# A change to a kernel

A Trainium2 kernel in Tile. Each change is traced through the code before it is run; then its result is given, and at the end why.

## The inputs

From the reference program:

~~~python
D_MODEL = 2048
BATCH = 1
SEQ = 256
DEPTH = 1
BLK = 128
EPS = 1e-6
NEG = -1e30
TINY = 1e-30
FORCE = 1e4
A_DILATIONS = (1, 4, 16)
A_WINDOWS = (128, 512, 2048)
A_GROUPS = 3
A_HEADS = 4
A_HD = 128
B_HEADS = 16
B_KV = 2
B_REP = B_HEADS // B_KV
B_HD = 64
CMP_LEN = 32
CMP_STRIDE = 16
CMP_HIDDEN = 128
SLC_LEN = 64
N_SEL = 16
WIN = 512
N_BRANCH = 2
X_HEADS = 4
X_HD = 128
N_MEM = 256
PEER_HEADS = 8
PEER_DK = 256
N_KEYS = 128
N_EXPERTS = N_KEYS * N_KEYS
PEER_TOPK = 16
PEER_V_SCALE = 0.25
A_QKV_COLS = 3 * A_GROUPS * A_HEADS * A_HD
B_Q_COLS = B_HEADS * B_HD
B_KV_COLS = 3 * 2 * B_KV * B_HD
B_GATE_COLS = B_HEADS * 3
MERGE_COLS = N_BRANCH * D_MODEL
IN_COLS = A_QKV_COLS + B_Q_COLS + B_KV_COLS + B_GATE_COLS + MERGE_COLS
SPLITS = [A_QKV_COLS, A_QKV_COLS + B_Q_COLS, A_QKV_COLS + B_Q_COLS + B_KV_COLS, A_QKV_COLS + B_Q_COLS + B_KV_COLS + B_GATE_COLS]
kernel_name = 'hybrid_dilated_nsa_peer_block'
_drawn_inputs = setup_inputs
def setup_inputs(seed: int = 0) -> dict:
    key = jax.random.key(seed)
    ks = jax.random.split(key, 25)
    L, D = DEPTH, D_MODEL
    def nrm(k, shape, scale):
        return jax.random.normal(k, shape, jnp.float32) * scale
    def gain(k, shape):
        return 1.0 + 0.01 * jax.random.normal(k, shape, jnp.float32)
    return {
        'x': nrm(ks[0], (BATCH, SEQ, D), 1.0),
        'mem': nrm(ks[1], (BATCH, N_MEM, D), 1.0),
        'norm_mix': gain(ks[2], (L, D)),
        'w_in': nrm(ks[3], (L, D, IN_COLS), D ** -0.5),
        'w_cmp_k1': nrm(ks[4], (L, CMP_LEN * B_HD, CMP_HIDDEN), (CMP_LEN * B_HD) ** -0.5),
        'w_cmp_k2': nrm(ks[5], (L, CMP_HIDDEN, B_HD), CMP_HIDDEN ** -0.5),
        'pe_cmp_k': nrm(ks[6], (L, CMP_LEN, B_HD), 0.1),
        'w_cmp_v1': nrm(ks[7], (L, CMP_LEN * B_HD, CMP_HIDDEN), (CMP_LEN * B_HD) ** -0.5),
        'w_cmp_v2': nrm(ks[8], (L, CMP_HIDDEN, B_HD), CMP_HIDDEN ** -0.5),
        'pe_cmp_v': nrm(ks[9], (L, CMP_LEN, B_HD), 0.1),
        'w_up_a': nrm(ks[10], (L, A_HEADS * A_HD, D), (A_HEADS * A_HD) ** -0.5),
        'w_up_b': nrm(ks[11], (L, B_HEADS * B_HD, D), (B_HEADS * B_HD) ** -0.5),
        'w_out': nrm(ks[12], (L, D, D), D ** -0.5),
        'norm_x': gain(ks[13], (L, D)),
        'norm_mem': gain(ks[14], (L, D)),
        'w_xq': nrm(ks[15], (L, D, X_HEADS * X_HD), D ** -0.5),
        'w_xkv': nrm(ks[16], (L, D, 2 * X_HEADS * X_HD), D ** -0.5),
        'w_xo': nrm(ks[17], (L, X_HEADS * X_HD, D), (X_HEADS * X_HD) ** -0.5),
        'norm_ffn': gain(ks[18], (L, D)),
        'w_pq': nrm(ks[19], (L, D, PEER_HEADS * PEER_DK), D ** -0.5),
        'sub_keys1': nrm(ks[20], (L, N_KEYS, PEER_DK // 2), (PEER_DK // 2) ** -0.5),
        'sub_keys2': nrm(ks[21], (L, N_KEYS, PEER_DK // 2), (PEER_DK // 2) ** -0.5),
        'expert_u': nrm(ks[22], (L, N_EXPERTS, D), D ** -0.5),
        'expert_v': nrm(ks[23], (L, N_EXPERTS, D), PEER_V_SCALE),
        'norm_final': gain(ks[24], (D,)),
    }
def setup_inputs(seed=0):
    import zlib
    import numpy as np
    out = dict(_drawn_inputs(seed))
    spreads = {}
    factors = {'norm_mix': 5.828,
     'pe_cmp_k': 8.0,
     'norm_x': 8.0,
     'norm_mem': 8.0,
     'norm_ffn': 34.336,
     'norm_final': 32.179}
    for name, (base, spread) in spreads.items():
        noise = np.random.default_rng([zlib.crc32(name.encode()), seed]).standard_normal(out[name].shape)
        drawn = base * np.exp(spread * noise) if base else spread * noise
        out[name] = __import__('jax').numpy.asarray(drawn.astype(out[name].dtype))
    for name, factor in factors.items():
        out[name] = (out[name] * factor).astype(out[name].dtype)
    return out
~~~

## The kernel

This version passes the check below. Parts that the changes do not touch are left out, as marked.

~~~python
from contextlib import ExitStack, contextmanager
import numpy as np
import concourse.bacc as _bacc
import concourse.bass as bass
import concourse.tile as tile
from concourse import mybir
from concourse.bass_utils import run_bass_kernel_spmd
F32 = mybir.dt.float32
R = mybir.dt.float32r
U32 = mybir.dt.uint32
AF = mybir.ActivationFunctionType
ALU = mybir.AluOpType
AX = mybir.AxisListType
PSUM = bass.MemoryType.PSUM
D = 2048
T = 256
KT = D // 128
EPS = 1e-6
NEG = -1e30
TINY = 1e-30
DIL = (1, 4, 16)
XSCALE = 128.0 ** -0.5
BSCALE = 0.125
# ... lines 24 to 34 stand in the diff
class Banks:
    def __init__(self, pool, tags):
        self.pool, self.tags, self.n = pool, tags, 0
    def tile(self, shape, dt, name):
        self.n += 1
        return self.pool.tile(shape, dt, name=name, tag=self.tags[(self.n - 1) % len(self.tags)])
def drain(gen):
    for _ in gen:
        pass
def setup(tc, I, out):
    c = Ctx()
    c.tc, c.nc, c.I, c.out = tc, tc.nc, I, out
    nc = c.nc
    c.guards = []
    def pool(name, bufs=1, space=None, side=None):
        kw = {}
        if space is not None:
            kw["space"] = space
        if side is not None:
            kw["side"] = side
        g = tc.tile_pool(name=name, bufs=bufs, **kw)
# ... lines 56 to 58 left out
    c.g_raw, c.rawp = pool("raw", 3)
    c.g_hl, c.hlp = pool("hl", 4)
    c.g_rp, c.rp = pool("rp")
    c.g_pp, c.pp = pool("ps", 1, PSUM)
    c.pj = Banks(c.pp, ["b0", "b1", "b2", "b3"])
    c.rfree = [f"rp{i}" for i in range(8)]
    c.bg = []
    c.n_tick, c.rate = 0, 1
    c.ident = c.cp.tile([128, 128], F32, name="ident")
    nc.gpsimd.dma_start(c.ident[:], I["cst"][:, 0:128])
    c.gains = c.cp.tile([128, 4, KT], F32, name="gains")
    nc.scalar.dma_start(c.gains[:], I["gains"])
    c.iota = c.cp.tile([128, 128], F32, name="iota")
    nc.gpsimd.dma_start(c.iota[:], I["cst"][:, 128:256])
# ... lines 73 to 75 left out
def rpage(c, shape, name):
    tag = c.rfree.pop(0)
    t = c.rp.tile(shape, R, name=name, tag=tag)
    return t, tag
def tick(c):
    c.n_tick += c.rate
    if c.n_tick < 1:
        return
    c.n_tick -= 1
    for g in list(c.bg):
        try:
            with c.tc.issue_after(c.last_sub):
                next(g)
            return
        except StopIteration:
            c.bg.remove(g)
def pipeline(items):
    depth = max(len(i) for i in items)
    for t in range(len(items) + depth - 1):
        for s in reversed(range(depth)):
            i = t - s
            if 0 <= i < len(items) and s < len(items[i]):
                items[i][s]()
        yield
def finish_bg(c):
    while c.bg:
        drain(c.bg.pop(0))
def split_unit(c, src, cols=512, raw=None, hl=None):
    nc = c.nc
    if raw is None:
        raw = c.rawp.tile([128, 2, 512], F32, name="raw", tag="raw")
    nc.sync.dma_start(raw[:, :, :cols], src)
    res = []
    for k in range(2):
# ... lines 110 to 114 left out
        nc.scalar.copy(h[:, :cols], raw[:, k, :cols])
        c.last_sub = nc.vector.tensor_sub(l[:, :cols], raw[:, k, :cols], h[:, :cols].bitcast(F32)).ins
        res.append((h, l))
    return res
def proj_tok(c, unit, nk, X, evac, cols=512):
    nc = c.nc
    ps = [c.pj.tile([128, 512], F32, name="pj") for _ in range(2)]
    for u in range(nk // 2):
        parts = split_unit(c, unit(u), cols)
        for k in range(2):
            kt = 2 * u + k
            h, l = parts[k]
            xh, xl = X(kt)
            for hf in range(2):
                s = slice(hf * 128, hf * 128 + 128)
# ... lines 130 to 133 left out
        tick(c)
    for hf in range(2):
        evac(hf, ps[hf])
def first_x(c, X):
    c.xz = c.cp.tile([128, 512], R, name="xz")
    c.nc.scalar.copy(c.xz[:, 0:256], X(0)[0].bitcast(F32))
    c.nc.scalar.activation(c.xz[:, 256:512], c.ident[:, 0:1].to_broadcast([128, 256]), AF.Copy, scale=0.0)
def proj_col(c, unit, nk, X, evac, step, pre=None):
    nc = c.nc
    ps = [c.pj.tile([128, 2, 256], F32, name="pj") for _ in range(2)]
    for u in range(nk // 2):
        if pre is not None:
            pre(u)
        parts = split_unit(c, unit(u))
        for k in range(2):
            kt = 2 * u + k
            h, l = parts[k]
            xh, xl = X(kt)
            for j in range(4):
                s = slice(j * 128, j * 128 + 128)
# ... lines 154 to 164 left out
def sumsq(c, ss, hf, nb, x, tmp):
    nc = c.nc
    if hf == 0:
        nc.scalar.activation(tmp[:, 0, :], x, AF.Square, accum_out=ss[:, hf, nb:nb + 1])
    else:
        nc.vector.scalar_tensor_tensor(tmp[:, 1, :], x, 1.0, x, ALU.mult, ALU.mult,
                                       accum_out=ss[:, hf, nb:nb + 1])
def rstd_of(c, ss, name):
    nc = c.nc
    ms = c.cp.tile([128, 2], F32, name=name + "_ms", tag="ms", bufs=2)
    rs = c.cp.tile([128, 2], F32, name=name + "_rs", tag="rs", bufs=2)
    nc.vector.reduce_sum(ms[:], ss[:], axis=AX.X)
    nc.vector.tensor_scalar(ms[:], ms[:], 1.0 / D, EPS, ALU.mult, ALU.add)
    nc.gpsimd.tensor_tensor(rs[:], ms[:], c.mhalf[:], op=ALU.pow)
    return rs
def rstd_row(c, rs, psp, pstag, name):
    nc = c.nc
    ps = psp.tile([128, 512], F32, name=pstag)
    for hf in range(2):
        nc.tensor.matmul(ps[:, hf * 128:hf * 128 + 128], rs[:, hf:hf + 1].to_broadcast([128, 128]), c.ident[:],
                         start=True, stop=True)
    row = c.cp.tile([128, 256], F32, name=name, tag="rsrow", bufs=2)
    nc.scalar.copy(row[:], ps[:, 0:256])
    return row
@contextmanager
def tc_after(c, insts):
    with ExitStack() as st:
        for i in insts:
            st.enter_context(c.tc.issue_after(i))
        yield
def new_ss(c, name):
    return c.cp.tile([128, 2, 4], F32, name=name, tag="ss", bufs=2)
def gain_T(c, src, dst, gi, nb, psp, pstag, qs=(0, 1)):
    nc = c.nc
    for q in qs:
        ps = psp.tile([128, 2, 256], F32, name=pstag)
        for k in range(2):
            o = (q * 2 + k) * 128
            for hf in range(2):
                nc.tensor.transpose(ps[:, k, hf * 128:hf * 128 + 128], src(hf)[:, o:o + 128], c.ident[:])
# ... lines 205 to 214 left out
def phase1(c):
    nc, I, pool = c.nc, c.I, c.pool
    c.g_p1, p1 = pool("p1")
    c.g_pr, pr = pool("pr", side="right")
    free = [(p1, f"pg{i}") for i in range(21)] + [(pr, f"pr{i}") for i in range(8)]
    def page(shape, name, dt=F32):
        p, tag = free.pop(0)
        return p.tile(shape, dt, name=name, tag=tag), (p, tag)
    scp, trp, pvp = Banks(c.pp, ["s0", "s1"]), Banks(c.pp, ["tr"]), Banks(c.pp, ["pv"])
    cst = I["cst"]
    tmp, tmp_s = page([128, 2, 512], "sqtmp")
    xs = [page([128, 2, 512], f"x{nb}") for nb in range(4)]
    for nb in range(4):
        for hf in range(2):
# ... lines 229 to 231 left out
    N = lambda kt: (nT[kt // 4][0][0][:, kt % 4, :], nT[kt // 4][1][0][:, kt % 4, :])
    xsrc = lambda hf, nb: xs[nb][0][:, hf, :]
    ss = new_ss(c, "ss0")
    for nb in range(4):
        last = gain_T(c, lambda hf, nb=nb: xsrc(hf, nb), N, 0, nb, c.pj, "pj")
    with tc_after(c, last):
        for nb in range(4):
# ... lines 239 to 243 left out
    tk = lambda: tick(c)
# ... lines 245 to 248 left out
    free.extend(s for _, s in xs)
# ... lines 250 to 270 left out
        for _ in range(6):
            yield
        for nb in range(4):
# ... lines 274 to 281 left out
        for nb in range(4):
# ... lines 283 to 300 left out
    free.extend(s for _, s in mem)
    attA, attB = pool("att", 2, side="right")
    ya = [page([128, 4, 256], "yah", R), page([128, 4, 256], "yal", R)]
    def item_a(hf, h, sh):
# ... lines 305 to 309 left out
        def scores():
            banks = [scp.tile([128, 2, 256], F32, name="sc") for _ in range(2)]
            sc = [banks[g // 2][:, g % 2, :nk] for g in range(3)]
            for g in range(3):
                nc.tensor.matmul(sc[g], aq[g][0][:, h, q0:q0 + 128], ak[g][0][:, h, 0:nk],
                                 start=True, stop=True)
            S = v["S"] = attB.tile([128, 4, 256], F32, name="S")
            st = v["st"] = attB.tile([128, 8], F32, name="st", bufs=4)
            for g in range(3):
                nc.vector.scalar_tensor_tensor(S[:, g, :nk], dmask[:, g, c0:], -A_SLOPES[g * 4 + h] / XSCALE,
                                               sc[g], ALU.mult, ALU.add)
            nc.vector.reduce_max(st[:, 0:1], S[:, 0:3, :nk], axis=AX.XY)
            nc.vector.tensor_scalar_mul(st[:, 1:2], st[:, 0:1], -XSCALE)
# ... lines 323 to 327 left out
        def flip():
            PT = v["PT"] = attB.tile([128, 8, 128], F32, name="PT")
            for i0 in range(0, len(pairs), 4):
                grp = pairs[i0:i0 + 4]
                tr = trp.tile([128, 4, 128], F32, name="tr")
# ... lines 333 to 335 left out
        def values():
            if h == 0:
                sh["pv"] = pvp.tile([128, 4, 128], F32, name="pv")
                sh["O"] = attB.tile([128, 4, 128], F32, name="O", bufs=1)
            pv = sh["pv"]
# ... lines 341 to 344 left out
        def out_t():
            tr = trp.tile([128, 4, 128], F32, name="tr")
# ... lines 347 to 352 left out
        for hf in range(2):
# ... lines 354 to 356 left out
        free.extend(s for _, s in aq + ak + av)
        yield
    c.bg.append(attn_a())
    c.rate = 0.5
# ... lines 361 to 376 left out
    def compress():
# ... lines 378 to 387 left out
        for which in range(2):
            w2s.append(attB.tile([128, 128], F32, name="w2"))
            nc.gpsimd.dma_start(w2s[-1][:], I["w2"][which])
            pes.append(attB.tile([128, 16], F32, name="pe"))
            nc.gpsimd.dma_start(pes[-1][:], I["pe"][which])
        yield
        for which in range(2):
            w1 = w1s[which]
            ps = trp.tile([128, 512], F32, name="tr")
            nc.tensor.matmul(ps[:, 0:256], perm[:], kvT[:, which, :], start=True, stop=True)
            X, X_s = page([128, 16, 32], "X")
# ... lines 399 to 410 left out
            hp = pvp.tile([128, 512], F32, name="pv")
# ... lines 412 to 436 left out
    def item_c(hf, sh):
        q0 = hf * 128
        v = {}
        def scores():
            cs = trp.tile([128, 16, 16], F32, name="tr")
            for r in range(8):
                nc.tensor.matmul(cs[:, 2 * r:2 * r + 2, :].rearrange("p a b -> p (a b)"),
                                 bq[r // 4][0][:, r % 4, q0:q0 + 128], kc[:], start=True, stop=True)
            Sc = v["Sc"] = attB.tile([128, 16, 16], F32, name="Sc", bufs=1)
            st = v["st"] = attB.tile([128, 2, 16], F32, name="cst16")
            nc.vector.scalar_tensor_tensor(Sc[:].rearrange("p a b -> p (a b)"), cs[:].rearrange("p a b -> p (a b)"),
                                           BSCALE, cmask[:, 128 + hf * 256:384 + hf * 256], ALU.mult, ALU.add)
            nc.vector.reduce_max(st[:, 0, :], Sc[:], axis=AX.X)
            nc.vector.tensor_sub(Sc[:], Sc[:], st[:, 0, :][:, :, None].to_broadcast([128, 16, 16]))
# ... lines 451 to 463 left out
            ct = trp.tile([128, 2, 128], F32, name="tr")
# ... lines 465 to 469 left out
    def item_b(hf, r, sh):
# ... lines 471 to 475 left out
        def scores():
            sc = [scp.tile([128, 2, 256], F32, name="sc") for _ in range(2)]
            for g in range(2):
                p = slice(g * 64, g * 64 + 64)
                for br in range(2):
                    nc.tensor.matmul(sc[g][:, br, :nk], bq[r // 4][0][p, r % 4, q0:q0 + 128],
                                     kvT[p, 2 + br, 0:nk], start=True, stop=True)
            S = v["S"] = attB.tile([128, 4, 256], F32, name="S")
            st = v["st"] = attB.tile([128, 4, 4], F32, name="stb")
            for g in range(2):
                nc.vector.scalar_tensor_tensor(
                    S[:, 2 * g:2 * g + 2, :nk], dmask[:, 3, c0:][:, None, :].to_broadcast([128, 2, nk]),
                    -B_SLOPES[g * 8 + r] / BSCALE, sc[g][:, :, :nk], ALU.mult, ALU.add)
            nc.vector.reduce_max(st[:, 0, :], S[:, :, :nk], axis=AX.X)
            nc.vector.tensor_scalar_mul(st[:, 1, :], st[:, 0, :], -BSCALE)
# ... lines 491 to 502 left out
        def flip():
            PT = v["PT"] = attB.tile([128, 8, 128], F32, name="PT")
            for i0 in range(0, len(pairs), 4):
                tr = trp.tile([128, 4, 128], F32, name="tr")
# ... lines 507 to 509 left out
        def values():
            if r % 4 == 0:
                sh["pv"] = pvp.tile([128, 4, 128], F32, name="pv")
            pv = sh["pv"]
# ... lines 514 to 526 left out
        c.rate = 0.5
        items = []
        for hf in range(2):
# ... lines 530 to 534 left out
    c.rate = 1
    mgen = {}
    for b in range(8):
        t = page([128, 2, 512], f"mg{b}")
        mg.append(t)
        def ev(hf, ps, t=t):
# ... lines 541 to 543 left out
    free.extend([s for _, s in bq] + [kvT_s, vtok_s, dmask_s, cmask_s])
# ... lines 545 to 550 left out
    xr = [page([128, 2, 512], f"xr{nb}") for nb in range(4)]
    for nb in range(4):
        nc.gpsimd.dma_start(xr[nb][0][:], I["x"][:, nb * 512:nb * 512 + 512].rearrange("(h p) f -> p h f", p=128))
# ... lines 554 to 561 left out
    def mix_T(nb):
        ga = mg[nb][0]
        for q in range(2):
            ps = trp.tile([128, 2, 256], F32, name="tr")
            for k in range(2):
                for hf in range(2):
                    o = (2 * q + k) * 128
                    nc.tensor.transpose(ps[:, k, hf * 128:hf * 128 + 128], ga[:, hf, o:o + 128], c.ident[:])
            split_ps(c, mx[nb][0][0][:, 2 * q:2 * q + 2, :], mx[nb][1][0][:, 2 * q:2 * q + 2, :], ps[:])
    for nb in range(4):
        ga, gb = mg[nb][0], mg[4 + nb][0]
        proj_tok(c, lambda u, b=nb: I["w_up_a"][b, u], 4, YA, gate_ev(ga))
        if nb:
            mix_T(nb - 1)
        proj_tok(c, lambda u, b=nb: I["w_up_b"][b, u], 8, YB, gate_ev(gb))
        for hf in range(2):
# ... lines 578 to 582 left out
    xk, xk_s = page([128, 4, 256], "xk")
    def last_mix():
        yield
        mix_T(3)
    c.rate = 1
    c.bg.append(last_mix())
    first_x(c, M)
    proj_col(c, lambda u: I["w_xkv"][0, u], KT, M, to_cols(xk, norm_m["row"]), tk)
    finish_bg(c)
    free.extend(s for _, s in mg + ya + yb)
    xv, xv_s = page([128, 2, 512], "xv")
    xq, xq_s = page([128, 4, 256], "xq")
    xn = [(page([128, 4, 256], f"xnh{i}", R), page([128, 4, 256], f"xnl{i}", R)) for i in range(4)]
# ... lines 596 to 599 left out
    for nb in range(4):
        proj_tok(c, lambda u, b=nb: I["w_out"][b, u], KT, MX, add_ev(xr[nb][0]))
        def x_T(nb=nb):
            gain_T(c, lambda hf: hsrc(hf, nb), XN, 1, nb, trp, "tr")
            if nb == 0:
                first_x(c, XN)
            for hf in range(2):
                sumsq(c, ssx, hf, nb, hsrc(hf, nb), tmp)
            if nb == 3:
                norm_x["rs"] = rstd_of(c, ssx, "nx")
                norm_x["row"] = rstd_row(c, norm_x["rs"], trp, "tr", "rowx")
# ... lines 611 to 614 left out
    def last_x():
        yield
        x_T()
    c.bg.append(last_x())
    xqp = []
    proj_col(c, lambda u: I["w_xq"][0, u], KT, XN, lambda i, ps: xqp.append(ps), tk)
# ... lines 621 to 626 left out
    for hf in range(2):
        q0 = hf * 128
        sc = [scp.tile([128, 2, 256], F32, name="sc") for _ in range(2)]
        for h in range(4):
            nc.tensor.matmul(sc[h // 2][:, h % 2, :], xq[:, h, q0:q0 + 128], xk[:, h, :], start=True, stop=True)
        S = attB.tile([128, 4, 256], F32, name="S")
        st = attB.tile([128, 4, 4], F32, name="stb")
        for i in range(2):
            nc.vector.reduce_max(st[:, 0, 2 * i:2 * i + 2], sc[i][:], axis=AX.X)
        nc.vector.tensor_scalar_mul(st[:, 1, :], st[:, 0, :], -XSCALE)
        for h in range(4):
            nc.scalar.activation(S[:, h, :], sc[h // 2][:, h % 2, :], AF.Exp, bias=st[:, 1, h:h + 1], scale=XSCALE,
                                 accum_out=st[:, 2, h:h + 1])
        nc.vector.reciprocal(st[:, 3, :], st[:, 2, :])
        xatt.append((S, st))
    proj_tok(c, lambda u: I["w_xkv"][1, u], KT, M, to_tok(xv, norm_m["rs"]))
    for hf in range(2):
# ... lines 644 to 646 left out
        for i0 in range(2):
            tr = trp.tile([128, 4, 128], F32, name="tr")
            for i in range(4):
                h, mt = 2 * i0 + i // 2, i % 2
                nc.tensor.transpose(tr[:, i, :], S[:, h, mt * 128:mt * 128 + 128], c.ident[:])
            (nc.scalar.copy if i0 else nc.vector.tensor_copy)(PT[:, 4 * i0:4 * i0 + 4, :], tr[:])
        pv = c.pj.tile([128, 4, 128], F32, name="pv")
        O = attB.tile([128, 4, 128], F32, name="O")
        for h in range(4):
            for mt in range(2):
                nc.tensor.matmul(pv[:, h, :], PT[:, 2 * h + mt, :], xv[:, mt, h * 128:h * 128 + 128],
                                 start=mt == 0, stop=mt == 1)
            if h % 2:
                nc.scalar.activation(O[:, h, :], pv[:, h, :], AF.Copy, scale=st[:, 3, h:h + 1])
            else:
                nc.vector.tensor_scalar_mul(O[:, h, :], pv[:, h, :], st[:, 3, h:h + 1])
        xatt[hf] = O
    for hf in range(2):
        q0 = hf * 128
        tr = Banks(c.pp, [("tr", "pv")[hf]]).tile([128, 4, 128], F32, name="tr")
        for h in range(4):
            nc.tensor.transpose(tr[:, h, :], xatt[hf][:, h, :], c.ident[:])
        split_ps(c, xo[0][0][:, :, q0:q0 + 128], xo[1][0][:, :, q0:q0 + 128], tr[:])
# ... lines 670 to 674 left out
    def f_T(nb):
        gain_T(c, lambda hf: hsrc(hf, nb), c.FN, 3, nb, trp, "tr")
        if nb == 0:
            first_x(c, c.FN)
        for hf in range(2):
            sumsq(c, ssf, hf, nb, hsrc(hf, nb), tmp)
        nc.sync.dma_start(c.h3[:, nb * 512:nb * 512 + 512].rearrange("(h p) f -> p h f", p=128), xr[nb][0][:])
    def last_f():
        yield
        f_T(3)
        c.rsf = rstd_of(c, ssf, "nf")
        c.rowf = rstd_row(c, c.rsf, trp, "tr", "rowf")
    for nb in range(4):
        proj_tok(c, lambda u, b=nb: I["w_xo"][b, u], 4, XO, add_ev(xr[nb][0]))
        if nb < 3:
            f_T(nb)
    c.rfree += [xo[0][1], xo[1][1]]
    fT += [rpage(c, [128, 2, 2, 256], f"f{i}") for i in (6, 7)]
    c.bg.append(last_f())
    c.pq0 = []
    proj_col(c, lambda u: I["w_pq"][0, u], KT, c.FN, lambda i, ps: c.pq0.append(ps), tk)
    finish_bg(c)
    attX.__exit__(None, None, None)
    for g in (c.g_p1, c.g_pr):
        g.__exit__(None, None, None)
def phase2(c):
    nc, I, pool = c.nc, c.I, c.pool
    g_s2, sp = pool("s2")
    g_ga, gap = pool("ga")
    g_w, wp = pool("wt")
    wta = wp.tile([128, NE1, NA], F32, name="wta")
    flat = wta[:].rearrange("p e n -> p (e n)")
    g_q, qp = pool("rt", side="right")
    skp, gpp = Banks(c.pp, ["s0", "s1"]), Banks(c.pp, ["tr", "pv"])
    up = Banks(c.pp, ["b0", "b1", "b2", "b3", "tr", "pv"])
    eT = [sp.tile([128, NA], F32, name=f"eT{i}") for i in range(3)]
    state = {"E": 0, "N": 0, "wtb": None}
    selm = sp.tile([128, SELW], F32, name="selm")
    nc.gpsimd.dma_start(selm[:], I["sel"])
    grp = []
    o = 0
    for gi, (t0, n, k) in enumerate(GROUPS):
        cc = 128 // k
        grp.append({"t0": t0, "n": n, "k": k, "cc": cc, "mask": selm[:, o:o + k], "sum": selm[:, o + k:o + k + 128],
                    "idx": sp.tile([128, cc], U32, name=f"idx{gi}"), "gate": sp.tile([128, cc], F32, name=f"gate{gi}"),
                    "a": sp.tile([128, cc], F32, name=f"a{gi}"), "rs": sp.tile([128, 1], F32, name=f"rs{gi}")})
        o += k + 128
    identr = qp.tile([128, 128], R, name="identr")
    nc.scalar.copy(identr[:], c.ident[:])
    sk = qp.tile([128, 2, 128], F32, name="sk")
    nc.gpsimd.dma_start(sk[:], I["sub_keys"])
    rep = qp.tile([128, len(GROUPS), 128], F32, name="rep")
    nc.gpsimd.dma_start(rep[:], I["rep"])
    for gi, g in enumerate(grp):
        g["rep"] = rep[:, gi, :]
    v = qp.tile([128, 2, 16, 16], F32, name="v")
    ix = qp.tile([128, 2, 16, 16], U32, name="ix")
# ... lines 732 to 818 stand in the diff
            nc.tensor.transpose(ps[:], ef[:, i, :], c.ident[:])
            nc.scalar.copy(eT[i][:, hf * 128:hf * 128 + na], ps[:, 0:na])
        yield
    def paced(ins):
        c.tc.add_manual_dep(ins.ins, c.last_sub.name, SYNC, reason="pace")
    def rows(g):
        x = g["x"] = gap.tile([128, D], F32, name="gx", tag="gx", bufs=2)
        gn = gap.tile([128, D], F32, name="ga", tag="ga", bufs=GA)
        for k in range(g["k"]):
            paced(nc.gpsimd.dma_start(x[k * g["n"]:(k + 1) * g["n"], :], c.h3[g["t0"]:g["t0"] + g["n"], :]))
        paced(nc.gpsimd.dma_start(gn[:], I["norm_ffn"].to_broadcast([128, D])))
        return lambda: nc.vector.scalar_tensor_tensor(x[:], x[:], g["rs"][:], gn[:], ALU.mult, ALU.mult)
    def fetch(g, i, table, use):
        t = gap.tile([128, D], F32, name="ga", tag="ga", bufs=GA)
        paced(nc.gpsimd.indirect_dma_start(out=t[:], out_offset=None, in_=table,
                                           in_offset=bass.IndirectOffsetOnAxis(ap=g["idx"][:, i:i + 1], axis=0)))
        return lambda: use(g, i, t)
    def dot(g, i, t):
        nc.vector.scalar_tensor_tensor(t[:], t[:], 1.0, g["x"][:], ALU.mult, ALU.mult, accum_out=g["a"][:, i:i + 1])
        if i == g["cc"] - 1:
            nc.scalar.activation(g["a"][:], g["a"][:], AF.Gelu_apprx_tanh)
            nc.vector.tensor_mul(g["a"][:], g["a"][:], g["gate"][:])
    def add(g, i, t):
        if i == 0:
            if g is grp[0]:
                g["acc"] = gap.tile([128, D], F32, name="acc", tag="gx", bufs=2)[:]
            else:
                o = 6144 + D * (grp.index(g) - 1)
                g["acc"] = flat[:, o:o + D]
            nc.vector.tensor_scalar_mul(g["acc"], t[:], g["a"][:, 0:1])
        else:
            nc.vector.scalar_tensor_tensor(g["acc"], t[:], g["a"][:, i:i + 1], g["acc"], ALU.mult, ALU.add)
    steps = []
    for g in grp:
        steps.append(lambda g=g: rows(g))
# ... lines 854 to 859 stand in the diff
            wait.append(st())
            if len(wait) == GA:
                wait.pop(0)()
            yield
        for w in wait:
            w()
    gq = []
    def gtick():
        state["unit"] = state.get("unit", 0) + 1
        if not gq:
            return
        if "rate" not in state:
            state["rate"] = len(steps) / (504 - state["unit"])
            state["g"] = 0.0
        state["g"] += state["rate"]
        while state["g"] >= 1 and gq:
            state["g"] -= 1
            drainstep()
    def drainstep():
        try:
            next(gq[0])
        except StopIteration:
            gq.pop(0)
    def spread():
# ... lines 884 to 890 stand in the diff
            for j in range(4):
                n = n0 + j
                oh1 = sp.tile([128, 128], F32, name="oh1", bufs=6)
                oh2 = sp.tile([128, 128], F32, name="oh2", bufs=6)
                nc.vector.tensor_scalar(oh1[:], c.iota[:], eT[0][:, n:n + 1], None, ALU.is_equal)
                nc.vector.tensor_scalar(oh2[:], c.iota[:], eT[1][:, n:n + 1], eT[2][:, n:n + 1],
                                        ALU.is_equal, ALU.mult)
                nc.tensor.matmul(gp[:, j, :], oh1[:], oh2[:], start=True, stop=True)
            gv = gp[:].rearrange("p n e -> p e n")
            ns = slice(n0, n0 + 4)
            Ea, Eb = min(state["E"], NE1), max(state["E"] - NE1, 0)
            if Ea:
                nc.vector.tensor_mul(wta[:, :Ea, ns], wta[:, :Ea, ns], gv[:, :Ea, :])
            if Ea < NE1:
                nc.scalar.copy(wta[:, Ea:, ns], gv[:, Ea:NE1, :])
            if Eb:
                nc.vector.tensor_mul(wtb[:, :Eb, ns], wtb[:, :Eb, ns], gv[:, NE1:NE1 + Eb, :])
            if Eb < 128 - NE1:
                nc.scalar.copy(wtb[:, Eb:, ns], gv[:, NE1 + Eb:, :])
# ... lines 910 to 917 stand in the diff
        if b:
            res = []
            proj_col(c, lambda u, b=b: I["w_pq"][b, u], KT, c.FN, lambda i, ps: res.append(ps), tk)
        for i in range(2):
# ... lines 922 to 937 stand in the diff
                ps = skp.tile([128, 3, NA], F32, name="sc")
                for k in range(n):
                    for i in range(2):
                        nc.tensor.matmul(ps[:, k, :], identr[:], c.FN(k0 + k)[i][:, 0:NA], start=i == 0 and k == 0,
# ... lines 942 to 953 stand in the diff
        t = p.tile([128, 2, 512], F32, name="raw", tag=tag)
        nc.sync.dma_start(t[:], src)
        return t
    c.rate = 2
    for b in range(32):
# ... lines 959 to 965 stand in the diff
                if b == 0:
                    nc.scalar.copy(x, wta[:, kt, :])
                    x = wta[:, kt, :]
                for j in range(4):
                    c.last_sub = nc.tensor.matmul(ps[j][:, 0:NA], raw[:, k, j * 128:j * 128 + 128], x,
                                                  start=kt == 0, stop=kt == KT - 1).ins
            for _ in range(2 if c.rate > 1 else 1):
                tick(c)
            gtick()
        while e0 >= NE1 and state["wtb"] is None:
            tick(c)
        Nd = state["N"]
        for j in range(4):
            e = e0 + j
            wt = wta[:, e, :] if e < NE1 else state["wtb"][:, e - NE1, :]
            if Nd:
                gl = sp.tile([128, NA], F32, name="gl", bufs=3)
                nc.scalar.activation(gl[:, :Nd], ps[j][:, :Nd], AF.Gelu_apprx_tanh)
                nc.vector.tensor_mul(wt[:, :Nd], wt[:, :Nd], gl[:, :Nd])
            if Nd < NA:
                nc.scalar.activation(wt[:, Nd:], ps[j][:, Nd:NA], AF.Gelu_apprx_tanh)
        state["E"] = e0 + 4
    finish_bg(c)
    order = [up.tags[(up.n + i) % 6] for i in range(6)]
    tags, spare = ["tr", "pv"] + order[:4], order[4:]
    yt = [c.pp.tile([128, 512], F32, name=f"y_{t}", tag=t) for t in tags]
# ... lines 992 to 997 stand in the diff
        c.last_sub = nc.tensor.matmul(o, raw[:, d // 4 % 2, d % 4 * 128:d % 4 * 128 + 128], wt,
                                      start=e == 0 and d % 3 == 0, stop=e == 127, skip_group_check=True).ins
    kept = {}
    for e in range(128):
        for u in range(2):
            raw = load(I["v"][e, u])
            for d in range(8 * u, 8 * u + 8):
                if e < 126:
                    mm(e, d, raw)
                else:
                    kept[e, d] = raw
            gtick()
        if e == 44:
            for nb in range(4):
                nc.gpsimd.dma_start(hres[nb], c.h3[:, nb * 512:nb * 512 + 512].rearrange("(h p) f -> p h f", p=128))
            for i in range(2):
                nc.gpsimd.dma_start(gb[i], I["norm_final"][:, i * 1024:i * 1024 + 1024].to_broadcast([128, 1024])
                                    .rearrange("p (a b) -> p a b", a=2))
    while gq:
        drainstep()
    ysb = [c.hlp.tile([128, 512], F32, name="ysb", tag="wh") for i in range(4)]
    ysb += [c.hlp.tile([128, 512], F32, name="ysb", tag="wl") for i in range(2)]
    sq = c.rawp.tile([128, 2, 512], F32, name="sq", tag="raw")
    fin = c.cp.tile([128, 2, 8], F32, name="fin")
    ss, rs = [fin[:, hf, 0:4] for hf in range(2)], [fin[:, hf, 5:6] for hf in range(2)]
    n1 = NA - 128
    def close(i):
        ds = range(3 * i, min(3 * i + 3, KT))
        for d in ds:
            for e in (126, 127):
                mm(e, d, kept[e, d])
        w = len(ds) * NA
        (nc.scalar.copy if i % 2 else nc.vector.tensor_copy)(ysb[i][:, 0:w], yt[i][:, 0:w])
    def turn(nb):
        zt = (spare, tags[0:2], tags[2:4], spare)[nb]
        z = [c.pp.tile([128, 512], F32, name=f"z{h}", tag=zt[h]) for h in range(2)]
# ... lines 1034 to 1048 stand in the diff
        nc.vector.reduce_sum(ms, ss[hf], axis=AX.X)
        nc.vector.tensor_scalar(ms, ms, 1.0 / D, EPS, ALU.mult, ALU.add)
        nc.gpsimd.tensor_tensor(rs[hf], ms, c.mhalf[:, 0:1], op=ALU.pow)
    def norm(hf, nb):
        x = hres[nb][:, hf, :]
        if nb == 0:
            nc.scalar.activation(x, x, AF.Copy, scale=rs[hf])
            nc.gpsimd.tensor_mul(x, x, gb[0][:, 0, :])
        else:
            nc.vector.scalar_tensor_tensor(x, x, rs[hf], gb[nb // 2][:, nb % 2, :], ALU.mult, ALU.mult)
    def store(hf, nb):
        nc.sync.dma_start(c.out[0, hf * 128:hf * 128 + 128, nb * 512:nb * 512 + 512], hres[nb][:, hf, :])
    close(0)
    close(1)
    turn(0)
    close(2)
    turn(1)
    close(3)
# ... lines 1067 to 1070 left out
    for hf in range(2):
        stat(hf)
    for hf in range(2):
        for nb in (0, 1, 2, 3):
            norm(hf, nb)
    for hf in range(2):
        for nb in (1, 2, 3, 0):
            store(hf, nb)
    for g in (g_w, g_ga, g_s2, state["g2"]):
        g.__exit__(None, None, None)
def build(tc, I, out):
    c = setup(tc, I, out)
# ... lines 1083 to 1088 left out
def units(w, nb, cols=512):
    k = w.shape[0]
    return np.ascontiguousarray(w.reshape(k // 256, 2, 128, nb, cols).transpose(3, 0, 2, 1, 4))
def constants():
# ... lines 1093 to 1098 left out
    for i, dil in enumerate(DIL):
# ... lines 1100 to 1102 left out
    for hf in range(2):
# ... lines 1104 to 1112 left out
def selections():
    row, cols = np.arange(128), []
    for t0, n, k in GROUPS:
        cols.append((row[:, None] // n) == np.arange(k)[None, :])
        cols.append((row[:, None] % n) + t0 - 128 == row[None, :])
    rep = [row[:, None] == t0 - 128 + row[None, :] % n for t0, n, _ in GROUPS]
    return np.concatenate(cols, 1).astype(np.float32), np.stack(rep, 1).astype(np.float32)
def pack(inp):
# ... lines 1121 to 1151 left out
    a["sel"], a["rep"] = selections()
    a["norm_final"] = np.ascontiguousarray(f("norm_final")[None, :])
    return a
def kernel(**inputs):
    nc = _bacc.Bacc("TRN2", target_bir_lowering=False, num_devices=1)
    arrays = pack(inputs)
    I = {k: nc.dram_tensor(f"in_{k}_dram", v.shape, mybir.dt.from_np(v.dtype), kind="ExternalInput").ap()
         for k, v in arrays.items()}
    out = nc.dram_tensor("out_0_dram", [1, T, D], F32, kind="ExternalOutput").ap()
    with tile.TileContext(nc) as tc:
        build(tc, I, out)
    r = run_bass_kernel_spmd(nc, [{f"in_{k}_dram": v for k, v in arrays.items()}], core_ids=[0])
    return r.results[0]["out_0_dram"]
~~~

## The check

Each version is built for the chip and then run in the instruction-level simulator with its race detector on. The run must end, and the outputs must be finite and agree with the reference within bounds. A version can fail by a data race, a semaphore race, a deadlock, NaN or inf, wrong values, a read of memory that it has not written, or a refusal by the build. The simulator fills memory that was never written with NaN and refuses most reads of bytes that still belong to an earlier tile. Tile gives a tile its slot at its first write; tiles of one tag take their slots in the order in which the code first writes them, while other ready work may be reordered; a deadlock over slots is found when the kernel is built.

## Change 1, to the kernel above

~~~diff
--- before.py
+++ after.py
@@ -24,11 +24,13 @@
 A_SLOPES = [float(np.float32(2.0 ** (-8.0 * (i + 1) / 12))) for i in range(12)]
 B_SLOPES = [float(np.float32(2.0 ** (-8.0 * (i + 1) / 16))) for i in range(16)]
 ROW_NAMES = ("norm_mix", "norm_x", "norm_mem", "norm_ffn")
-NA = 168
-GROUPS = ((192, 64, 2), (176, 16, 8), (168, 8, 16))
+NA = 160
+GROUPS = ((192, 64, 2), (160, 32, 4))
 SELW = sum(k + 128 for _, _, k in GROUPS)
-NE1 = 79
+NE1 = 76
+NPF = 7
 GA = 3
+LAG = 6
 SYNC = mybir.DependencyInfo(mybir.DependencyClass.Sync, mybir.DependencyReason.DATA)
 class Ctx:
     pass
@@ -732,87 +734,83 @@
     ixf = qp.tile([128, 2, 16, 16], F32, name="ixf")
     vs = qp.tile([128, 2, 8, 16], F32, name="vs")
     ci = qp.tile([128, 2, 8, 16], U32, name="ci")
+    cands = {}
     def top16(vals, idx, src, tmp):
         nc.vector.max(vals[:, 0:8], src)
         nc.vector.max_index(idx[:, 0:8], vals[:, 0:8], src)
         nc.vector.match_replace(tmp, vals[:, 0:8], src, -3.0e38)
         nc.vector.max(vals[:, 8:16], tmp)
         nc.vector.max_index(idx[:, 8:16], vals[:, 8:16], tmp)
-    def route_keys(b, sb):
-        for hf in (1, 0):
-            for j in range(4):
-                a = 4 * b + j
-                tmp = qp.tile([128, 256], F32, name="tmp", bufs=2)
-                top16(v[:, hf, a, :], ix[:, hf, a, :], sb[:, hf, j, :], tmp[:, 0:128])
-                yield
-    def route_sums(hf):
-        def item(h):
-            w = {}
-            def sums():
-                w["c"] = qp.tile([128, 16, 16], F32, name="cand", bufs=2)
-                nc.gpsimd.tensor_tensor(w["c"][:], v[:, hf, 2 * h, :][:, :, None].to_broadcast([128, 16, 16]),
+    efs = [qp.tile([128, 4, 128], F32, name=f"ef{hf}") for hf in range(2)]
+    def route(b, hf, sb):
+        for j in range(4):
+            a = 4 * b + j
+            tmp = qp.tile([128, 256], F32, name="tmp", bufs=2)
+            top16(v[:, hf, a, :], ix[:, hf, a, :], sb[:, j, :], tmp[:, 0:128])
+            if j % 2:
+                h = a // 2
+                cand = qp.tile([128, 16, 16], F32, name="cand", bufs=2)
+                nc.gpsimd.tensor_tensor(cand[:], v[:, hf, 2 * h, :][:, :, None].to_broadcast([128, 16, 16]),
                                         v[:, hf, 2 * h + 1, :][:, None, :].to_broadcast([128, 16, 16]), op=ALU.add)
-            def best():
-                tmp = qp.tile([128, 256], F32, name="tmp", bufs=2)
-                top16(vs[:, hf, h, :], ci[:, hf, h, :], w["c"][:].rearrange("p a b -> p (a b)"), tmp[:])
-            return [sums, best]
-        yield from pipeline([item(h) for h in range(8)])
+                cands[h, hf] = cand
+            yield
+        nc.vector.tensor_copy(ixf[:, hf, 4 * b:4 * b + 4, :], ix[:, hf, 4 * b:4 * b + 4, :])
+        for h in (2 * b, 2 * b + 1):
+            tmp = qp.tile([128, 256], F32, name="tmp", bufs=2)
+            top16(vs[:, hf, h, :], ci[:, hf, h, :], cands.pop((h, hf))[:].rearrange("p a b -> p (a b)"), tmp[:])
+            yield
+        cif = ci[:, hf, 2 * b:2 * b + 2, :].rearrange("p b c -> p (b c)")
+        for s in range(2):
+            iu = qp.tile([128, 32], U32, name="iu", bufs=2)
+            fl = qp.tile([128, 32], F32, name="fl", bufs=2)
+            if s == 0:
+                nc.vector.tensor_single_scalar(iu[:], cif, 4, op=ALU.logical_shift_right)
+            else:
+                nc.vector.tensor_single_scalar(iu[:], cif, 15, op=ALU.bitwise_and)
+            nc.vector.tensor_copy(fl[:], iu[:])
+            eq = qp.tile([128, 32, 16], F32, name="eq", bufs=2)
+            nc.vector.tensor_tensor(eq[:], fl[:][:, :, None].to_broadcast([128, 32, 16]),
+                                    c.iota[:, 0:16][:, None, :].to_broadcast([128, 32, 16]), op=ALU.is_equal)
+            for k in range(2):
+                h = 2 * b + k
+                nc.vector.tensor_tensor(eq[:, 16 * k:16 * k + 16, :], eq[:, 16 * k:16 * k + 16, :],
+                                        ixf[:, hf, 2 * h + s, :][:, None, :].to_broadcast([128, 16, 16]), op=ALU.mult)
+            nc.vector.reduce_sum(efs[hf][:, s, b * 32:b * 32 + 32], eq[:], axis=AX.X)
+            yield
     def assign(hf):
-        nc.vector.tensor_copy(ixf[:, hf].rearrange("p b c -> p (b c)"), ix[:, hf].rearrange("p b c -> p (b c)"))
-        ef = qp.tile([128, 4, 128], F32, name="ef", bufs=1)
+        ef = efs[hf]
         gs = qp.tile([128, 2, 8], F32, name="gs")
         g3 = ef[:, 2, :].rearrange("p (a c) -> p a c", c=16)
         v3 = vs[:, hf, :, :]
         nc.vector.tensor_sub(g3, v3, v3[:, :, 0:1].to_broadcast([128, 8, 16]))
         nc.scalar.activation(g3, g3, AF.Exp)
+        if hf == 1:
+            nc.vector.scalar_tensor_tensor(ef[:, 3, :], ef[:, 0, :], 128.0, ef[:, 1, :], ALU.mult, ALU.add)
         yield
         nc.vector.reduce_sum(gs[:, 0, :], g3, axis=AX.X)
         nc.vector.reciprocal(gs[:, 1, :], gs[:, 0, :])
         nc.vector.tensor_mul(g3, g3, gs[:, 1, :][:, :, None].to_broadcast([128, 8, 16]))
-        fl = []
-        for s in range(2):
-            iu = qp.tile([128, 128], U32, name="iu")
-            fl.append(qp.tile([128, 128], F32, name=f"fl{s}"))
-            cif = ci[:, hf].rearrange("p b c -> p (b c)")
-            if s == 0:
-                nc.vector.tensor_single_scalar(iu[:], cif, 4, op=ALU.logical_shift_right)
-            else:
-                nc.vector.tensor_single_scalar(iu[:], cif, 15, op=ALU.bitwise_and)
-            nc.vector.tensor_copy(fl[s][:], iu[:])
-        yield
-        for s in range(2):
-            for h4 in range(4):
-                eq = qp.tile([128, 32, 16], F32, name="eq", bufs=2)
-                nc.vector.tensor_tensor(eq[:], fl[s][:, h4 * 32:h4 * 32 + 32][:, :, None].to_broadcast([128, 32, 16]),
-                                        c.iota[:, 0:16][:, None, :].to_broadcast([128, 32, 16]), op=ALU.is_equal)
-                for k in range(2):
-                    h = 2 * h4 + k
-                    nc.vector.tensor_tensor(eq[:, 16 * k:16 * k + 16, :], eq[:, 16 * k:16 * k + 16, :],
-                                            ixf[:, hf, 2 * h + s, :][:, None, :].to_broadcast([128, 16, 16]), op=ALU.mult)
-                nc.vector.reduce_sum(ef[:, s, h4 * 32:h4 * 32 + 32], eq[:], axis=AX.X)
-                yield
-        if hf == 1:
-            nc.vector.scalar_tensor_tensor(ef[:, 3, :], ef[:, 0, :], 128.0, ef[:, 1, :], ALU.mult, ALU.add)
-            for g in grp:
-                k, cc = g["k"], g["cc"]
-                pr = skp.tile([128, 1], F32, name="sc")
-                nc.tensor.matmul(pr[:], g["rep"], c.rsf[:, 1:2], start=True, stop=True)
-                nc.scalar.copy(g["rs"][:], pr[:])
-                ps = skp.tile([128, 2, 128], F32, name="sc")
-                nc.tensor.matmul(ps[:].rearrange("p a b -> p (a b)"),
-                                 g["rep"],
-                                 ef[:, 2:4, :].rearrange("p a b -> p (a b)"), start=True, stop=True)
-                for i in range(2):
-                    m = qp.tile([128, k, cc], F32, name="gm", bufs=1)
-                    nc.vector.tensor_tensor(m[:], ps[:, i, :].rearrange("p (k c) -> p k c", k=k),
-                                            g["mask"][:, :, None].to_broadcast([128, k, cc]), op=ALU.mult)
-                    if i == 0:
-                        nc.vector.reduce_sum(g["gate"][:], m[:].rearrange("p k c -> p c k"), axis=AX.X)
-                    else:
-                        r = qp.tile([128, cc], F32, name="gr", bufs=1)
-                        nc.vector.reduce_sum(r[:], m[:].rearrange("p k c -> p c k"), axis=AX.X)
-                        nc.vector.tensor_copy(g["idx"][:], r[:])
-                yield
+        for _ in range(LAG):
+            yield
+        for g in grp if hf == 1 else ():
+            k, cc = g["k"], g["cc"]
+            pr = skp.tile([128, 1], F32, name="sc")
+            nc.tensor.matmul(pr[:], g["rep"], c.rsf[:, 1:2], start=True, stop=True)
+            nc.scalar.copy(g["rs"][:], pr[:])
+            ps = skp.tile([128, 2, 128], F32, name="sc")
+            nc.tensor.matmul(ps[:].rearrange("p a b -> p (a b)"), g["rep"],
+                             ef[:, 2:4, :].rearrange("p a b -> p (a b)"), start=True, stop=True)
+            for i in range(2):
+                m = qp.tile([128, k, cc], F32, name="gm", bufs=1)
+                nc.vector.tensor_tensor(m[:], ps[:, i, :].rearrange("p (k c) -> p k c", k=k),
+                                        g["mask"][:, :, None].to_broadcast([128, k, cc]), op=ALU.mult)
+                if i == 0:
+                    nc.vector.reduce_sum(g["gate"][:], m[:].rearrange("p k c -> p c k"), axis=AX.X)
+                else:
+                    r = qp.tile([128, cc], F32, name="gr", bufs=1)
+                    nc.vector.reduce_sum(r[:], m[:].rearrange("p k c -> p c k"), axis=AX.X)
+                    nc.vector.tensor_copy(g["idx"][:], r[:])
+            yield
         na = min(128, NA - 128 * hf)
         for i in range(3):
             ps = skp.tile([128, 128], F32, name="sc")
@@ -854,6 +852,19 @@
         steps += [lambda g=g, i=i: fetch(g, i, I["ur"], dot) for i in range(g["cc"])]
     for g in grp:
         steps += [lambda g=g, i=i: fetch(g, i, I["vr"], add) for i in range(g["cc"])]
+    steps.insert(len(steps) - grp[1]["cc"] + 8, lambda: fold(grp[0]))
+    def fold(g):
+        for nb in range(4):
+            z = c.pp.tile([128, 512], F32, name="zf", tag=state["spare"][nb % 2])
+            r = share_sums(g, z, nb)
+            x = state["hres"][nb][r, 1, :]
+            nc.vector.tensor_add(x, x, z[r, :])
+        return lambda: None
+    def share_sums(g, z, nb):
+        r = slice(g["t0"] - 128, g["t0"] - 128 + g["n"])
+        nc.tensor.matmul(z[r, :], g["sum"][:, r], g["acc"][:, nb * 512:nb * 512 + 512], start=True, stop=True,
+                         skip_group_check=True)
+        return r
     def gathered():
         wait = []
         for st in steps:
@@ -884,7 +895,7 @@
         g_q.__exit__(None, None, None)
         state["g2"], wbp = pool("wtb", side="right")
         wtb = state["wtb"] = wbp.tile([128, 128 - NE1, NA], F32, name="wtb")
-        c.rate = 0.5
+        c.rate = (NA // 4 + 1) / (236 - state["unit"])
         up.tags = ["b0", "b1", "b2", "b3", "s0", "s1"]
         for n0 in range(0, NA, 4):
             gp = gpp.tile([128, 4, 128], F32, name="gp")
@@ -910,8 +921,21 @@
             state["N"] = n0 + 4
             yield
     c.rate = 1
-    keys = []
-    tk = lambda: tick(c)
+    front = []
+    page = lambda o, n=1024: flat[:, 16 * NA + o:16 * NA + o + n]
+    pf = [page(1024 * i).rearrange("p (a b) -> p a b", a=2) for i in range(NPF)]
+    ahead = []
+    def tk():
+        state["pq"] = state.get("pq", 0) + 1
+        if state["pq"] % 3 == 0 and len(ahead) < NPF:
+            i = len(ahead)
+            nc.sync.dma_start(pf[i], I["u"][i // 8, i % 8])
+            ahead.append(pf[i])
+        tick(c)
+        tick(c)
+    def last():
+        yield from assign(0)
+        yield from spread()
     for b in range(4):
         qt = qp.tile([128, 4, 256], F32, name="qt", bufs=1)
         res = c.pq0
@@ -922,16 +946,24 @@
             nc.vector.tensor_mul(qt[:, 2 * i:2 * i + 2, :], res[i][:],
                                  c.rowf[:, None, :].to_broadcast([128, 2, 256]))
         def scores(b=b, qt=qt):
-            sb = qp.tile([128, 2, 4, 128], F32, name="sb", bufs=2)
-            for hf in range(2):
+            sb = [page(1024 * NPF + 512 * b, 512).rearrange("p (a b) -> p a b", a=4),
+                  qp.tile([128, 4, 128], F32, name="sb", bufs=2)]
+            for hf in (1, 0):
                 ps = skp.tile([128, 4, 128], F32, name="sc")
                 for j in range(4):
                     nc.tensor.matmul(ps[:, j, :], qt[:, j, hf * 128:hf * 128 + 128], sk[:, j % 2, :],
                                      start=True, stop=True)
-                nc.scalar.copy(sb[:, hf, :, :], ps[:])
+                nc.scalar.copy(sb[hf][:], ps[:])
+            c.bg.append(route(b, 0, sb[0]))
+            if b == 3:
+                c.bg.append(last())
             yield
-            yield from route_keys(b, sb)
-        c.bg.append(scores())
+            yield from route(b, 1, sb[1][:])
+            if b == 3:
+                yield from assign(1)
+                gq.append(gathered())
+        front.append(scores())
+        c.bg.insert(sum(g in front for g in c.bg), front[-1])
         if b == 0:
             for k0 in range(0, KT, 3):
                 n = min(3, KT - k0)
@@ -942,12 +974,8 @@
                                          stop=i == 1, skip_group_check=True)
                 nc.vector.tensor_mul(wta[:, k0:k0 + n, :], ps[:, 0:n, :],
                                      c.rowf[:, None, 0:NA].to_broadcast([128, n, NA]))
-    def begin():
-        gq.append(gathered())
-        yield
-    c.bg += [route_sums(1), assign(1), begin(), route_sums(0), assign(0), spread()]
     xr = [c.rp.tile([128, 6, NA], F32, name=f"xr{i}", tag=f"rp{i}") for i in range(3)]
-    raws = Banks(None, [(c.rawp, "raw")] * 3 + [(c.rp, f"rp{i}") for i in range(3, 8)])
+    raws = Banks(None, [(c.rawp, "raw")] * 3 + [(c.rp, f"rp{i}") for i in range(3, 8)] + [(sp, "rawx")])
     def load(src):
         raws.n += 1
         p, tag = raws.tags[(raws.n - 1) % len(raws.tags)]
@@ -959,7 +987,8 @@
         e0 = 4 * b
         ps = [up.tile([128, 512], F32, name="up") for _ in range(4)]
         for u in range(8):
-            raw = load(I["u"][b, u])
+            i = 8 * b + u
+            raw = ahead[i] if i < len(ahead) else load(I["u"][b, u])
             for k in range(2):
                 kt = 2 * u + k
                 x = xr[kt // 6][:, kt % 6, :]
@@ -992,6 +1021,7 @@
     wpage = lambda i: flat[:, i * 1024:i * 1024 + 1024].rearrange("p (a b) -> p a b", a=2)
     hres = [wpage(i) for i in range(4)]
     gb = [wpage(4 + i) for i in range(2)]
+    state["spare"], state["hres"] = spare, hres
     def mm(e, d, raw):
         wt = wta[:, e, :] if e < NE1 else state["wtb"][:, e - NE1, :]
         o = yt[d // 3][:, d % 3 * NA:d % 3 * NA + NA]
@@ -1034,15 +1064,14 @@
         y = [ysb[d // 3][:, d % 3 * NA:d % 3 * NA + NA] for d in range(4 * nb, 4 * nb + 4)]
         for i in range(4):
             nc.tensor.transpose(z[0][:, i * 128:i * 128 + 128], y[i][:, 0:128], c.ident[:])
-        for j, g in enumerate(grp):
-            nc.tensor.matmul(z[1][:], g["sum"], g["acc"][:, nb * 512:nb * 512 + 512], start=j == 0,
-                             stop=j == len(grp) - 1, skip_group_check=True)
-            for i in range(4 if j == 0 else 0):
-                nc.tensor.matmul(z[1][0:n1, i * 128:i * 128 + 128], y[i][:, 128:NA], c.ident[:],
-                                 start=False, stop=False, skip_group_check=True)
+        for i in range(4):
+            nc.tensor.matmul(z[1][0:n1, i * 128:i * 128 + 128], y[i][:, 128:NA], c.ident[:], start=i == 0, stop=True,
+                             skip_group_check=True)
+        share_sums(grp[1], z[1], nb)
         for hf in range(2):
             x = hres[nb][:, hf, :]
-            nc.vector.tensor_add(x, x, z[hf][:])
+            n = 128 if hf == 0 else GROUPS[0][0] - 128
+            nc.vector.tensor_add(x[0:n], x[0:n], z[hf][0:n, :])
             nc.scalar.activation(sq[:, hf, :], x, AF.Square, accum_out=ss[hf][:, nb:nb + 1])
     def stat(hf):
         ms = fin[:, hf, 4:5]
~~~

### Trace

1. Hunks in order.
   - Constants: NA 168→160, two GROUPS, NE1 79→76; NPF and LAG are new.
   - Routing: `route(b, hf, sb)` replaces `route_keys`/`route_sums`. Two `efs` tiles, dict `cands`, pool `rt` tags `tmp`, `cand`, `iu`, `fl`, `eq`. `assign` is shortened.
   - Gather steps: `fold` inserted, `share_sums` on PSUM tags in `spare`.
   - `spread`: new rate.
   - Front: `page`, `pf`, `tk`, `last`, and `sb` partly in `flat`.
   - `begin` removed; `raws` gains `(sp, "rawx")`.
   - Main loop reads `ahead`. `turn` is split by partitions.

2. Token cover. 0–159 are dense; `(160, 32, 4)` covers 160–191 and `(192, 64, 2)` covers 192–255. k·n is 128 in both, cc is 32 and 64, so 128 experts per token are kept. `selections` derives masks from GROUPS. Three NA columns make 480 fp32, under one 512-column bank.

3. Overlays in `flat`. It holds 76·160 = 12160 elements, and 16·NA = 2560. `pf[0]` is 2560–3583 and `pf[6]` ends at 9728; `sb` pages run from 9728 (b=0) to 11776 (b=3). They are disjoint, inside, and clear of x̂ in rows 0–15.

4. Can `spread` or an activation overwrite these before their reads are traced? `pf` is read in b=0. In the main loop rate is 2, with two ticks per unit, so b=0 gives 16 nexts. `scores(3)` is at the front and takes 1 + 8 (`route`) + 10 (`assign(1)`: 1, six LAG, two groups, one) = 19. `last` cannot start in b=0. The activation writes rows 4b..4b+3 and reaches row 16 at b=4, row 60 (first `sb` page) at b=15. Remaining routing plus `assign(0)` needs about 38 nexts in all, near unit 19, b=2. The old reads precede the new writes in program order, so Tile's WAR tracking orders them.

5. `ahead`. The place where `proj_col` calls `step` is left out. With one call per unit, 24 calls give entries at 3, 6, ..., 21, seven in all. Any other count is safe too, since `ahead[i] if i < len(ahead) else load(...)` falls back. `I["u"][i // 8, i % 8]` is `[0, i]`, which is unit i of b=0.

6. Slots of `cand` (bufs=2), held from j=1, 3 until the `top16` of h. Can a fresh `scores` at the front of `c.bg` strand a partly run `route(b, 0)`? With 8 steps, 16 ticks per projection:
   - b=1: nine nexts of `scores(0)`, seven of `route(0,0)`; its candidates are consumed at nexts 5 and 6.
   - b=2: nine, one to end `route(0,0)`, six of `route(1,0)`; both consumed.
   - b=3: nine, two, five of `route(2,0)`; h=4 consumed, h=5 still held.

   `scores(3)` then runs `route(3,1)`. Its first candidate takes the slot freed by h=4. Its second finds one slot held by h=5 and the other by its own first.

7. Is that a cycle? The second `gpsimd.tensor_tensor` waits for a slot. The h=6 `top16` reads only the first candidate, and its `tmp` is first written before that of h=7, so it needs nothing from the second. When it ends, the first slot is free, the second candidate is written, and h=7 follows. Slots come from a free pool, and other ready work may pass the blocked write. Had both candidates been held, the in-order `tmp` tag would have closed a cycle; on this count only one is. With 16 steps per projection every `route` would finish inside it. This one closes with little margin.

8. Other `rt` tags. `iu`, `fl`, `eq` live within one next. `qt` (bufs=1) of b is read in the first next of `scores(b)`, before the next projection's `qt` writes. `sb` is used inside its own generator.

9. Written before read. `efs[1][:, 0:2]` is filled for b=0..3 by the time `assign(1)` runs, because `yield from route(b, 1, ...)` precedes it and earlier fronts come first. For hf=0 the list is `[scores(3), route(2,0), route(3,0), last]`, so `assign(0)` follows all. Slot 3 of `efs[0]` is never written, but the transposes take i in 0..2 and the group matmul runs only for hf=1. `ixf` is copied per b before its use. `cif` is logical on U32, then copied to F32, all on VectorE.

10. `spread` rate: `236 - state["unit"]` is about 216, so no division by zero. `n_tick` holds a surplus from rate 2, so the 40 steps run early; each branch on `Ea`/`Eb` handles any E. `g_q.__exit__` comes after every `qp` reader is traced: gathers use `sp` tiles.

11. `fold`. Steps number 194 + 1; the insert index is 194−32+8 = 170. gq begins near unit 10 with rate 195/494 ≈ 0.395, so fold is near unit 440, e≈92. `hres` loads are traced at e=44, and `state["spare"], state["hres"]` are set before that loop. All group 0 `add` calls are popped, since only three entries wait. Group 1's `acc`, 6144–8191, covers rows up to 51; its first write is near e=84, after those `mm` reads.

12. PSUM in `share_sums`. Group 0 writes partitions 64–127 with M=64, group 1 writes 32–63 with M=32; starts are at 64 and 32, which the Trainium skill's TensorE page lists as column-tile positions. K is 128 throughout, so no different row tiles share a bank. The columns `g["sum"][:, r]` map row % n + t0−128 to the right token.

13. `turn` on `z[1]`. n1 = 32: the i=0 matmul starts quadrant 0; i=1..3 write clear columns without start and overwrite. `share_sums(grp[1])` starts quadrant 1. Does its start clear the first group? The Trainium skill's PSUM page makes the zero region bank × written quadrants, so no. The add reads 0:64, all written; 64:128 got its share in `fold`, once. For hf=0 n is 128. VectorE has one PSUM input, and operands start in matching quadrants.

14. `zf` uses the two banks not held by `yt`; four tiles alternate, each released by its add before `turn(0)` takes `spare`, after `while gq`.

15. `raws` is 9 long. Loads number 249 + 256 = 505; the last four use indices 6, 7, 8, 0, so one `raw` slot is kept and `sq` finds a free one of three. `rawx` adds 4096 bytes to `sp`; `wta` loses 53088−48640 = 4448, `selm` about 592. `wtb` gains 352. `rt` shrinks, with `sb` down 4096 and `efs` up 2048. Space does not grow.

16. Weighing: no fault was found on the printed lines. The riskiest new accesses are the `flat` overlays, closed by `scores(3)` needing 19 nexts before `last`; the `cand` slots at the b=3 turn are the remaining doubt, as a deadlock, and rest on the unseen `step` cadence. The forecast is a pass.

Verdict before the run: it passes the check (chance of passing: 77 in 100).

### Result

The version deadlocked.

~~~text
DeadlockException: Deadlock detected!
Tile gp_10644 (needed by I-10649, InstMatmult from kernel.py::909) is waiting for a slot of tag 'pv' of pool 'ps' (bufs=1); all of that tag's slots are held by up_10560.
Tile gl_10826 (needed by I-10827, InstActivation from kernel.py::1012) is waiting for a slot of tag 'gl' (without tag= or offset=, a tile's tag is its name) of pool 's2' (bufs=3); all of that tag's slots are held by gl_10814, gl_10818, gl_10822.
Tile raw_11487 (needed by I-11488, InstDMACopy from kernel.py::983) is waiting for a slot of tag 'rp7' of pool 'rp' (bufs=1); all of that tag's slots are held by raw_11146.
Tile raw_11526 (needed by I-11527, InstDMACopy from kernel.py::983) is waiting for a slot of tag 'rawx' of pool 's2' (bufs=1); all of that tag's slots are held by raw_11180.
Tile oh1_10728 (needed by I-10730, InstTensorScalarPtr from kernel.py::906) is waiting for a slot of tag 'oh1' (without tag= or offset=, a tile's tag is its name) of pool 's2' (bufs=6); all of that tag's slots are held by oh1_10645, oh1_10650, oh1_10655, oh1_10660, oh1_10718, oh1_10723.
Tile oh2_10729 (needed by I-10731, InstTensorScalarPtr from kernel.py::907) is waiting for a slot of tag 'oh2' (without tag= or offset=, a tile's tag is its name) of pool 's2' (bufs=6); all of that tag's slots are held by oh2_10646, oh2_10651, oh2_10656, oh2_10661, oh2_10719, oh2_10724.
Tile raw_11560 (needed by I-11561, InstDMACopy from kernel.py::983) is waiting for a slot of tag 'raw' (without tag= or offset=, a tile's tag is its name) of pool 'raw' (bufs=3); all of that tag's slots are held by raw_11214, raw_11253, raw_11287.
Tile raw_11667 (needed by I-11668, InstDMACopy from kernel.py::983) is waiting for a slot of tag 'rp3' of pool 'rp' (bufs=1); all of that tag's slots are held by raw_11326.
Tile raw_11706 (needed by I-11707, InstDMACopy from kernel.py::983) is waiting for a slot of tag 'rp4' of pool 'rp' (bufs=1); all of that tag's slots are held by raw_11360.
[cut]
~~~

## Trying a fix

The message, which is cut at its end, has `gp_10644` waiting for `pv`, held by `up_10560`, and `gl_10826` waiting for three held `gl` slots. The old `up.tags` give block 2 the tags `b2`, `b3`, `tr`, `pv`, so `up_10560` is likely its `ps[3]`. The shorter remainder of the routing in the main loop lets `spread` begin inside that block, and the surplus in `n_tick` lets several chunks be traced before its epilogue. `Nd` then covers the chunk in `gp_10644`, so the three `gl` multiplies need it, the fourth Gelu needs a `gl`, and only that Gelu frees `pv`. The replacement of `route_sums` and the old `assign`, together with the second `tick(c)` in `tk`, set this off. The `raw` and `oh` waits follow from the cycle. A repair must let all four Gelus of a block read their banks before any multiply; four `gl` slots do so wherever `spread` starts.

~~~diff
--- before.py
+++ after.py
@@ -1009,5 +1009,5 @@
             wt = wta[:, e, :] if e < NE1 else state["wtb"][:, e - NE1, :]
             if Nd:
-                gl = sp.tile([128, NA], F32, name="gl", bufs=3)
+                gl = sp.tile([128, NA], F32, name="gl", bufs=4)
                 nc.scalar.activation(gl[:, :Nd], ps[j][:, :Nd], AF.Gelu_apprx_tanh)
                 nc.vector.tensor_mul(wt[:, :Nd], wt[:, :Nd], gl[:, :Nd])
~~~

With four slots every bank of the block that `spread` enters is read without waiting for `gp`, and later blocks hold neither `tr` nor `pv`. The new slot costs 640 bytes per partition. The left pools had shrunk by about 1088 and `wtb` grew by 352, so the total stays about 96 bytes below the passing kernel. `fold` and the split `turn` have not run yet and could hide a second fault, but they look sound, so a pass is likely. Chance of passing: 82 in 100.

The patched version passed the check.

The run confirms that four `gl` slots break the cycle and that what it hid passes; the patched version was not run on a chip. The patch cures the fault and gives up 640 bytes per partition. Two statements are too strong. "only that Gelu frees `pv`": the Gelu on `ps[j][:, Nd:NA]` reads that bank too. "A repair must let all four Gelus": keeping `gp` off the current block's banks would also do.

## Why change 1 failed

A slot is freed only after its tile's last access, here its last reader, so a tile may not wait for a bank whose reader depends on that tile's own result. The rule comes from the slot-limited pools that the message reports.

In the kernel before the change the same tag switch and the same three `gl` slots stood. About 53 to 56 nexts preceded `spread` there, counted and not run. At 16 per block that put its start in block 3, whose banks are b0 to b3, so `gp` met no bank of the block in progress.

On a chip. The build stops while the instructions are being ordered, so no program exists and nothing reaches a chip.

The trace in hindsight. Step 10 is where it went wrong: the `spread` rate and "each branch on `Ea`/`Eb` handles any E" were checked, but neither the line `up.tags = [...]` nor the banks of `gp` were. Step 4 had already placed the start "near unit 19, b=2".

Assumed without checking: that moving the start of `spread` to another block leaves the "tr"/"pv" handover as safe as before. While the six-tag list is in force, four tiles per block put pv at j=3 only where b % 3 == 2. With one call of `step` per kt instead, the remaining count is 35, still block 2, so the unseen cadence did not matter.

Steps 12 to 14 treated the sharing of PSUM for `share_sums`, `turn` and `zf`, not for `gp`. Steps 6 and 7 looked for a deadlock in `cand`; the patched version passes with `cand` unchanged, so their conclusion of no cycle held. Step 16 therefore ranked the wrong doubt.

To carry over. When a change moves the moment at which a background generator reassigns a tag list, find which tiles of the block in progress still hold the old tags, and follow each holder's release through later slot-limited tiles such as `gl` back to the data that the new tile must produce.
